# A change to a kernel

A Trainium2 kernel in raw Bass. Each change is traced through the code before it is run; then its result is given, and at the end why.

## The inputs

From the reference program:

~~~python
D_MODEL = 1024
BATCH = 1
SEQ = 256
DEPTH = 1
MEM_LEN = 256
HEAD_DIM = 64
N_HEADS = D_MODEL // HEAD_DIM
N_KV_GROUPS = 4
HEADS_PER_GROUP = N_HEADS // N_KV_GROUPS
CMP_BLOCK = 32
CMP_STRIDE = 16
SEL_BLOCK = 64
SEL_TOP_N = 16
WINDOW = 512
Q_BLOCK = 128
SEL_Q_CHUNK = 16
CONV_CH = D_MODEL
CONV_WIDTH = 31
X_HEADS = 4
X_HEAD_DIM = D_MODEL // X_HEADS
D_FF = int(math.ceil(8 * D_MODEL / 3 / 256)) * 256
REL_BUCKETS = 32
REL_MAX_DIST = 128
EPS = 1e-6
SPLIT_SIZES = (
    2 * CONV_CH,
    N_HEADS * HEAD_DIM,
    N_KV_GROUPS * HEAD_DIM,
    N_KV_GROUPS * HEAD_DIM,
    N_KV_GROUPS * HEAD_DIM,
    N_KV_GROUPS * HEAD_DIM,
    N_KV_GROUPS * HEAD_DIM,
    N_KV_GROUPS * HEAD_DIM,
    3 * N_HEADS,
    D_MODEL,
    D_MODEL,
)
N_IN = sum(SPLIT_SIZES)
SPLIT_POINTS = tuple(int(v) for v in np.cumsum(SPLIT_SIZES)[:-1])
D_MIX = D_MODEL
D_A = D_MIX // 2
D_B = D_MIX - D_A
A_GROUPS = 8
A_GROUP_DIM = D_A // A_GROUPS
CHUNK = 128
B_HEADS = 8
N_KEYS = 128
def setup_inputs(seed=0):
    out = dict(first_inputs(seed))
    for name, value in second_inputs(seed + 1).items():
        if name != "x":
            out[name + "_2"] = value
    return out
def setup_inputs(seed=0):
    import zlib
    import numpy as np
    out = dict(_drawn_inputs(seed))
    spreads = {}
    factors = {'norm_mix_g': 3.104,
     'conv_ln_g': 2.726,
     'norm_x_g': 6.649,
     'ln_v_g_2': 10.55,
     'ln_v_b_2': 9.861,
     'b_spatial_2': 10.412,
     'out_norm_a_g_2': 10.774,
     'out_norm_b_g_2': 10.305,
     'norm2_g_2': 9.936,
     'final_norm_g_2': 8.178,
     'conv_dw_b': 3.234,
     'conv_ln_b': 4.726,
     'norm_ffn_g': 4.305}
    for name, (base, spread) in spreads.items():
        noise = np.random.default_rng([zlib.crc32(name.encode()), seed]).standard_normal(out[name].shape)
        drawn = base * np.exp(spread * noise) if base else spread * noise
        out[name] = __import__('jax').numpy.asarray(drawn.astype(out[name].dtype))
    for name, factor in factors.items():
        out[name] = (out[name] * factor).astype(out[name].dtype)
    return out
~~~

## The kernel

This version passes the check below. Parts that the changes do not touch are left out, as marked.

~~~python
from contextlib import ExitStack
import math
import numpy as np
import concourse.bass as bass
from concourse import mybir
F32 = mybir.dt.float32
F32R = mybir.dt.float32r
U32 = mybir.dt.uint32
ALU = mybir.AluOpType
ACT = mybir.ActivationFunctionType
AX = mybir.AxisListType.X
P = 128
S = 256
TT = S // P
SHIFTS = 16
D = 1024
KC = D // P
RING = 4
EPS = 1e-6
NEG = -1e30
# ... lines 21 to 28 left out
H2, HD2 = 8, 64
# ... lines 30 to 45 left out
(G_MIX, G_X, G_FFN, G_FINAL, G_NORM1, G_NORM2, CONV_B, CONV_LNG, CONV_LNB, G_OUT2, G_BOTH) = range(11)
def build(nc, stream, xT_d, memT_d, cols_d, dw_d, onehot_d, relb_d, pos_d, w1_d, w2_d, ident_d, iota_d,
          lnv_d, rope_d, wsT_d, bs_d, lc_d, skT_d, fg_d, out_d):
    ctx = ExitStack()
    with ctx:
# ... lines 51 to 57 left out
        a_hi = sb("operand_hi", [P, KC, S], F32R)
        a_lo = sb("operand_lo", [P, KC, S], F32R)
# ... lines 60 to 62 left out
        ident = sb("ident", [P, P])
# ... lines 64 to 106 left out
        cols = at(32568, 11, KC)
# ... lines 108 to 116 left out
        q2, k2, v2 = (at(8192 + 1024 * n, TT, 512) for n in range(3))
# ... lines 118 to 122 left out
        qk2T = at(13824, 2, 4, S)
        lc = at(15872, TT, S)
        mix = at(16384, 2, TT, 512)
        tmpA = at(18432, TT, 512)
        tmpB = at(19456, TT, 512)
        prob2 = at(20480, 2, 512)
        pT2 = at(21504, 8, 512)
# ... lines 130 to 155 left out
        bank = [ctx.enter_context(nc.psum_tensor(f"bank{b}", [P, 512], F32)) for b in range(8)]
# ... lines 157 to 161 left out
        bank_free = [sem(f"bank_free{b}") for b in range(8)]
# ... lines 163 to 175 left out
        opnd_hi = sem("opnd_hi")
# ... lines 177 to 220 left out
        s2 = sem("s2")
        s2_biased = sem("s2_biased")
        s2_exp = sem("s2_exp")
        p2t = sem("p2t")
        o2 = sem("o2")
        mix_ready = sem("mix_ready")
        mix_t = sem("mix_t")
        mix_split = sem("mix_split")
# ... lines 229 to 245 left out
        U = FIRST
        (O_MEM, O_MIX, O_CONV, O_Y, O_X, O_XO, O_FFN, O_2, O_MIX2, O_PEER, O_EXP) = range(11)
# ... lines 248 to 285 left out
        def _(pe):
            def take(b, name=None):
                if uses[b]:
                    pe.wait_ge(bank_free[b], uses[b])
                uses[b] += 1
                if name is not None:
                    filled[name] = (b, uses[b])
            def drained(*banks):
                for b in banks:
                    pe.wait_ge(bank_free[b], uses[b])
# ... lines 296 to 319 left out
            def row_unit(u0, j, b, first=None):
                s = (u0 + j) % RING
                unit(u0 + j)
                for k in range(2):
                    c = 2 * j + k
                    if first is not None:
                        chunk_ready(first, c)
                    n0 = slice(k * 512, (k + 1) * 512)
                    for t in range(TT):
                        t0 = slice(t * P, (t + 1) * P)
                        o = bank[b + t][:, :]
                        pe.matmul(o, a_hi[:, c, t0], w_hi[:, s, n0], start=c == 0, stop=False)
                        pe.matmul(o, a_hi[:, c, t0], w_lo[:, s, n0], start=False, stop=False)
                        m = pe.matmul(o, a_lo[:, c, t0], w_hi[:, s, n0], start=False, stop=c == KC - 1)
                m.then_inc(unit_done, 1)
            def operand(k):
                if k in FROM_PSUM:
                    drained(4, 5, 6, 7)
# ... lines 338 to 379 left out
            drained(0)
            take(2, "kcmp")
            pe.matmul(bank[2][:, 0:G * NCMP], w2[0:HD, 0, :], cmid[0:HD, 0, :], start=True, stop=True).then_inc(cmp_o, 1)
            drained(1)
# ... lines 384 to 388 left out
            drained(*range(8))
# ... lines 390 to 441 left out
            for t in range(TT):
                t0 = slice(t * P, (t + 1) * P)
                take(4 + t, ("gates", t))
                for c in range(KC):
# ... lines 446 to 449 left out
                    m = pe.matmul(o, a_lo[:, c, t0], w_hi[:, s, n0], start=False, stop=c == KC - 1)
            m.then_inc(unit_done, 1)
            project_rows(U["v"], 6, "v")
            drained(4, 5)
# ... lines 454 to 465 left out
            drained(0, 1)
            pe.matmul(bank[0][:, 0:S], ones[:], csum, start=True, stop=True).then_inc(conv_sum, 1)
            for n in range(GATE_UNITS, 16):
                if n == GATE_UNITS + 1:
                    take(1, "cvar")
# ... lines 471 to 475 left out
            def rows_out(u, n, xh, xl, name, landed_bank):
                unit(u)
                if n == 0:
                    for b in range(4):
                        take(b, (name, b))
                for c in range(KC):
                    c0 = slice(c * P, (c + 1) * P)
# ... lines 483 to 496 left out
            def x_scores(h):
                for k in range(2):
                    emptied(pe, ("xq", 2 * h + k))
                take(6, ("xs", h))
# ... lines 501 to 505 left out
            def x_transposes(h):
                pe.wait_ge(xs_scaled, h + 1)
                take(7, ("xpt", h))
                for kt in range(2):
                    for t in range(TT):
                        m = pe.transpose(bank[7][:, kt * S + t * P:kt * S + (t + 1) * P],
                                         xprob[:, h % 2, t * S + kt * P:t * S + (kt + 1) * P], ident[:])
                m.then_inc(xpt, 1)
            def x_values(h):
                b0 = 4 if h else 2
                emptied(pe, ("xpt", h))
                drained(b0, b0 + 1)
                if h >= 2:
                    pe.wait_ge(xo_ready, 2 * h)
                for k in range(2):
                    d0 = h * XHD + k * P
                    for kt in range(2):
                        m = pe.matmul(bank[b0 + k][:, 0:S], vx[:, kt, d0:d0 + P], xpT[:, h % 2, kt * S:(kt + 1) * S],
                                      start=kt == 0, stop=kt == 1)
                    m.then_inc(xo_done, 1)
            def x_out(n):
                pe.wait_ge(xo_ready, max(n + 1, 2))
                xh, xl = (h_hi, h_lo) if n < 2 else (a_hi, a_lo)
# ... lines 529 to 556 left out
            def ffn_up(u, slot, b, free, first=None):
# ... lines 558 to 560 left out
                for c in range(KC):
                    c0 = slice(c * P, (c + 1) * P)
                    if first is not None:
                        chunk_ready(first, c)
                    m = three(bank[b][:, 0:S], w_hi[:, slot, c0], w_lo[:, slot, c0], a_hi[:, c, :], a_lo[:, c, :],
                              c == 0, c == KC - 1)
                m.then_inc(unit_done, 1)
            def ffn_down(u, slot, f, par, first=False, last=False):
                pe.wait_ge(lo_ready, u + 1)
                pe.wait_ge(hid_ready, f + 1)
                for c in range(KC):
                    c0 = slice(c * P, (c + 1) * P)
# ... lines 573 to 589 left out
            for b in range(4):
                take(b, ("ffn", b))
# ... lines 592 to 607 left out
            def rotated_transposes(n):
                pe.wait_ge(roped, n + 1)
                for half in range(2):
                    take(6 + half, ("qk", n, half))
                    for j in range(2):
                        c = 2 * half + j
                        for t in range(TT):
                            src = (q2, k2)[n][:, t, c * P:(c + 1) * P]
                            m = pe.transpose(bank[6 + half][:, j * S + t * P:j * S + (t + 1) * P], src, ident[:])
                    m.then_inc(qk_t, 1)
            rotated_transposes(0)
            project_rows(U["ua"], 4, "ua")
            rotated_transposes(1)
            pe.wait_ge(ln2, TT)
            pe.wait_ge(const2_in, 96)
            for t in range(TT):
                take(t, ("mixed", t))
                for g in range(8):
# ... lines 626 to 648 stand in the diff
                        emptied(pe, ("v2", t))
                take(b, ("o2", h))
                for t in range(TT):
                    for kt in range(2):
                        m = pe.matmul(bank[b][:, t * HD2:(t + 1) * HD2], pT2[:, h, kt * S + t * P:kt * S + (t + 1) * P],
                                      v2[:, kt, h * HD2:(h + 1) * HD2], start=kt == 0, stop=kt == 1)
# ... lines 655 to 692 stand in the diff
                emptied(pe, ("wq2", hp))
                take(b, ("sk", hp))
                for t in range(TT):
                    m = pe.matmul(bank[b][:, t * NK:(t + 1) * NK], qq[:, hp, t * P:(t + 1) * P], skT[:, hp % 2, :],
                                  start=True, stop=True)
                m.then_inc(sk_s, 1)
            for n in range(2 * PH):
                project_cols(U["wq2"] + n, 4 + n % 2, ("wq2", n), O_PEER if n == 0 else None)
                if n == 1:
# ... lines 702 to 705 left out
                if n == 2:
                    for t in range(TT):
                        for half in range(2):
                            b = 2 * t + half
                            take(b)
                            for j in range(4):
                                pe.matmul(bank[b][:, j * P:(j + 1) * P], xT[:, 4 * half + j, t * P:(t + 1) * P], ident[:],
                                          start=j == 0, stop=False, skip_group_check=True)
            subkey_scores(2 * PH - 1)
            def expert_up(u, slot, b, free, first=None):
                pe.wait_ge(lo_ready, u + 1)
                pe.wait_ge(bank_free[b], free)
                for c in range(KC):
                    c0 = slice(c * P, (c + 1) * P)
                    if first is not None:
                        chunk_ready(first, c)
                    m = three(bank[b][:, 0:S], w_hi[:, slot, c0], w_lo[:, slot, c0], a_hi[:, c, :], a_lo[:, c, :],
# ... lines 723 to 732 left out
            for t in range(TT):
                pe.wait_ge(routed, t + 1)
                take(6 + t, ("route", t))
                for n in range(3):
                    m = pe.transpose(bank[6 + t][:, n * P:(n + 1) * P], pick[:, n, t, :], ident[:])
# ... lines 738 to 759 left out
            def expert_down(u, slot, n, par, last=False):
                pe.wait_ge(lo_ready, u + 1)
                pe.wait_ge(ehid_ready, n + 1)
                for t in range(TT):
                    t0 = slice(t * P, (t + 1) * P)
                    for half in range(2):
                        n0 = slice(half * 512, (half + 1) * 512)
# ... lines 767 to 780 left out
        def _(pool):
# ... lines 782 to 785 left out
            pool.dma_start(cols[:, 0:10, :], cols_d).then_inc(consts_in, 16)
            pool.dma_start(ident[:], ident_d).then_inc(consts_in, 16)
# ... lines 788 to 811 left out
            for kv, (name, src) in enumerate((("kc", kcT), ("vc", vcT))):
                for j in range(2):
                    emptied(pool, (name, j))
                for odd in range(2):
                    r = slice(odd * HD, (odd + 1) * HD)
# ... lines 817 to 823 left out
            for hh in range(NH):
# ... lines 825 to 827 left out
                for b in range(3):
                    for t in range(TT):
                        n0, n1 = [(0, P), (P, 384)][t] if b < 2 else (t * NCMP, (t + 1) * NCMP)
                        v = prob[:, s, 384 * b + n0:384 * b + n1]
                        ins = pool.tensor_scalar(v, v, rinv[:, s, 2 * b + t:2 * b + t + 1], 1.0, ALU.mult, ALU.mult)
# ... lines 833 to 844 left out
            for h in range(XH):
                pool.wait_ge(xs_rinv, h + 1)
                emptied(pool, ("xs", h))
                for t in range(TT):
                    v = xprob[:, h % 2, t * S:(t + 1) * S]
                    ins = pool.tensor_scalar(v, v, rinv[:, h % 2, t:t + 1], 1.0, ALU.mult, ALU.mult)
                ins.then_inc(xs_scaled, 1)
            pool.wait_ge(norm_sum, 3)
            for dst, src in ((wsT, wsT_d), (rope, rope_d), (bs, bs_d), (lc, lc_d), (skT, skT_d), (iota, iota_d)):
# ... lines 854 to 858 left out
            for n in range(BLOCKS):
# ... lines 860 to 862 left out
                for j in range(TB):
                    token = slice(n * TB + j, n * TB + j + 1)
# ... lines 865 to 869 left out
        def _(act):
            rounded, seq = [0], [0]
            def hi(u, slot):
# ... lines 873 to 875 left out
                act.activation(w_hi[:, slot, :], raw[:, slot, :], ACT.Copy).then_inc(hi_ready, 1)
            def hi_to(n):
                for u in range(rounded[0], min(n, UNITS)):
                    hi(u, u % RING)
                rounded[0] = max(rounded[0], n)
# ... lines 881 to 887 left out
            def copy_cols(name, n, dst, scale=1.0, func=ACT.Copy):
                from_unit(U[name] + n)
                b, _ = filled[(name, n)]
                act.activation(dst, bank[b][:, 0:S], func, scale=scale).then_inc(bank_free[b], 1)
            def copy_rows(name, first, dst, scale=1.0, func=ACT.Copy):
                from_unit(first + 3)
                for t in range(TT):
                    b, _ = filled[(name, t)]
                    act.activation(dst[t], bank[b][:, :], func, scale=scale).then_inc(bank_free[b], 1)
# ... lines 897 to 908 left out
            def operand(k, source, ready, first=0, scale=None):
                hi_to(FIRST_USE[k] + RING - 1)
                act.wait_ge(unit_done, FIRST_USE[k]) if FIRST_USE[k] else None
                for c in range(KC):
                    ready(c)
                    act.activation(a_hi[:, c, :], source(c), ACT.Copy, scale=1.0 if scale is None else scale(c))\
                       .then_inc(opnd_hi, 1)
# ... lines 916 to 920 left out
            for half in range(2):
                act.wait_ge(mem_in[half], 16)
                for c in range(half * KC // 2, (half + 1) * KC // 2):
                    act.activation(a_hi[:, c, :], hf[:, c, :], ACT.Copy).then_inc(opnd_hi, 1)
# ... lines 925 to 931 left out
            act.activation(brow[0:NH, 0:S], bank[2][0:NH, 0:S], ACT.Copy).then_inc(bank_free[2], 1)
# ... lines 933 to 986 left out
            def gate_copy(n, b=7):
                act.wait_ge(unit_done, U["gattn"] + n + 1)
                dst = gatt[:, n, :] if n < KC else gcon[:, n - KC, :]
                act.activation(dst, bank[b][:, 0:S], ACT.Copy).then_inc(bank_free[b], 1)
            def probs_out(hh):
# ... lines 992 to 995 left out
                for b in range(2):
                    act.activation(pT[:, s, b, :], bank[4 + b][:, :], ACT.Copy).then_inc(bank_free[4 + b], 1)
            for pair in range(NH // 2):
# ... lines 999 to 1001 left out
                if gate_unit(2 * pair) is not None:
                    hi_to(U["gattn"] + gate_unit(2 * pair) + RING)
# ... lines 1004 to 1010 left out
                if gate_unit(2 * pair + 1) is not None:
                    hi_to(U["gattn"] + gate_unit(2 * pair + 1) + RING)
# ... lines 1013 to 1017 left out
            def late_gate(n):
                hi_to(U["gattn"] + n + RING)
# ... lines 1020 to 1026 left out
            for c in range(KC):
                act.wait_ge(conv_ln, c + 1)
                act.activation(sq[:, c, :], hf[:, c, :], ACT.Silu, bias=cols[:, CONV_LNB, c:c + 1]).then_inc(conv_act, 1)
# ... lines 1030 to 1035 left out
            for i, (kind, n) in enumerate(PWOUT):
                hi_to(U["pwout"] + i + RING)
                if kind == 1 and n + 2 < KC or i == 1 or i == 2:
# ... lines 1039 to 1042 left out
                    act.activation(h_hi[:, k % 2, :], hf[:, k, :], ACT.Copy).then_inc(opnd_hi, 1)
            def tail_operand(name, k, gain, released):
                act.wait_ge(unit_done, FIRST_USE[k] - 1)
                for c in range(KC):
# ... lines 1047 to 1049 left out
                    act.activation(a_hi[:, c, :], xT[:, c, :], ACT.Copy, scale=cols[:, gain, c:c + 1]).then_inc(opnd_hi, 1)
# ... lines 1051 to 1062 left out
            def x_copy(h):
# ... lines 1064 to 1066 left out
                act.activation(xpT[:, h % 2, :], bank[7][:, :], ACT.Copy).then_inc(bank_free[7], 1)
            def x_hi(h):
                for k in range(2):
                    c = 2 * h + k
                    act.wait_ge(xo_done, c + 1)
                    dst = h_hi if h == 0 else a_hi
                    act.activation(dst[:, c, :], bank[(4 if h else 2) + k][:, 0:S], ACT.Copy).then_inc(opnd_hi, 1)
            q0, o0 = U["xq"] + RING + 1, U["xo"] + RING + 1
            hi_to(q0 + 1)
            norm(N_X)
            hi_to(q0 + 2)
            x_exp(0)
            hi_to(q0 + 4)
            x_copy(0)
            x_exp(1)
            hi_to(q0 + 5)
            x_hi(0)
            hi_to(q0 + 6)
            x_copy(1)
            x_exp(2)
            hi_to(o0)
# ... lines 1088 to 1090 left out
            hi_to(o0 + 1)
            x_hi(2)
            hi_to(o0 + 2)
            x_copy(3)
            hi_to(o0 + 3)
            x_hi(3)
            hi_to(U["ffn"] + RING - 1)
# ... lines 1098 to 1102 left out
            def ffn_hi(par, f):
                act.wait_ge(ffn_prod, f + 1)
                act.activation(h_hi[:, par, :], act2[:, par, :], ACT.Copy).then_inc(hid_hi, 1)
# ... lines 1106 to 1123 left out
            hi_to(u + RING)
            ffn_silu(1, n0[2] + 1 + f // 2)
            hi_to(u + 1 + RING)
            ffn_hi(1, f)
            hi_to(U["va"] + RING - 1)
            tail_operand("ffn", O_2, G_BOTH, None)
            hi_to(U["va"] + 3 + RING)
# ... lines 1131 to 1135 left out
            def copy_scaled(name, dst, col, func=ACT.Copy):
                from_unit(U[name] + 3)
                for t in range(TT):
                    b, _ = filled[(name, t)]
                    act.activation(dst[:, t, :], bank[b][:, :], func, scale=col[:, t:t + 1]).then_inc(bank_free[b], 1)
            norm(N_2, 7)
            copy_scaled("va", va, pcol, ACT.Gelu_apprx_tanh)
            hi_to(U["q2"] + 1 + RING)
# ... lines 1144 to 1146 left out
            def rotated_copies(n):
                for half in range(2):
                    act.wait_ge(qk_t, 2 * n + half + 1)
                    act.activation(qk2T[:, n, 2 * half:2 * half + 2, :].rearrange("p a b -> p (a b)"), bank[6 + half][:, :],
                                   ACT.Copy).then_inc(bank_free[6 + half], 1)
            rotated_copies(0)
            copy_scaled("ua", ua, pcol, ACT.Gelu_apprx_tanh)
            rotated_copies(1)
            def exp2(h):
                s = h % 2
                act.wait_ge(s2_biased, h + 1)
                for t in range(TT):
                    v = prob2[:, s, t * S:(t + 1) * S]
# ... lines 1160 to 1188 stand in the diff
            rcol = sums[:, 1, 0:TT]
            def subkey_copy(hp):
                act.wait_ge(sk_s, hp + 1)
                b, _ = filled[("sk", hp)]
                act.activation(sc[:, :, hp, :], bank[b][:, 0:S].rearrange("p (t k) -> p t k", t=TT), ACT.Copy)\
                   .then_inc(bank_free[b], 1)
            for j in range(2 * PH):
                copy_cols("wq2", j, qq[:, j, :])
                if j == 1:
# ... lines 1198 to 1215 left out
            for t in range(TT):
                act.activation(pick[:, 2, t, :], pick[:, 2, t, :], ACT.Exp, scale=rcol[:, t:t + 1]).then_inc(c_exp, 1)
            for t in range(TT):
                act.wait_ge(route_t, t + 1)
                act.activation(routeT[:, :, t * P:(t + 1) * P], bank[6 + t][:, 0:384].rearrange("p (a b) -> p a b", a=3), ACT.Copy)\
# ... lines 1221 to 1226 left out
            def hidden_hi(n, par):
                act.activation(h_hi[:, par, :], wall[:, bass.ds(n, 1), :].rearrange("p a t -> p (a t)"), ACT.Copy)\
# ... lines 1229 to 1270 left out
            def fin_std(t):
                act.wait_ge(stat_ready, TT + 3 + t)
                act.activation(rinv[:, 0, t:t + 1], rinv[:, 0, t:t + 1], ACT.Sqrt, bias=eps[:, 0:1], scale=1.0 / D).then_inc(stat_std, 1)
# ... lines 1274 to 1280 left out
        def _(dve):
            split_done, seq = [0], [0]
            def lo(u, slot):
                dve.wait_ge(hi_ready, u + 1)
                dve.tensor_tensor(w_lo[:, slot, :], raw[:, slot, :], w_hi[:, slot, :].bitcast(F32), ALU.subtract)\
                   .then_inc(lo_ready, 1)
            def lo_to(n):
                for u in range(split_done[0], min(n, UNITS)):
                    lo(u, u % RING)
                split_done[0] = max(split_done[0], n)
# ... lines 1291 to 1300 left out
            def normed(n, gain, dst):
                rstd(("norm", n))
                for c in range(KC):
                    dve.scalar_tensor_tensor(dst[:, c, :], xT[:, c, :], cols[:, gain, c:c + 1], std[:], ALU.mult, ALU.mult)\
                       .then_inc(norm_out, 1)
            def scaled_rest(k, gain):
                lo_to(FIRST_USE[k] + RING - 1)
                for c in range(KC):
                    dve.wait_ge(opnd_hi, KC * k + c + 1)
                    dve.scalar_tensor_tensor(a_lo[:, c, :], xT[:, c, :], cols[:, gain, c:c + 1], a_hi[:, c, :].bitcast(F32),
                                             ALU.mult, ALU.subtract).then_inc(opnd_ready, 1)
            def operand_rest(k, source):
                lo_to(FIRST_USE[k] + RING - 1)
                h0 = KC * k
                for c in range(KC):
                    dve.wait_ge(opnd_hi, h0 + c + 1)
                    dve.tensor_tensor(a_lo[:, c, :], source(c), a_hi[:, c, :].bitcast(F32), ALU.subtract)\
# ... lines 1318 to 1325 left out
            for half in range(2):
                for c in range(half * KC // 2, (half + 1) * KC // 2):
                    dve.wait_ge(opnd_hi, c + 1)
                    dve.tensor_tensor(a_lo[:, c, :], hf[:, c, :], a_hi[:, c, :].bitcast(F32), ALU.subtract).then_inc(opnd_ready, 1)
# ... lines 1330 to 1334 left out
            dve.tensor_tensor(cols[:, G_BOTH, :], cols[:, G_FINAL, :], cols[:, G_NORM1, :], ALU.mult)
            dve.memset(mean2[:, :, 0], 1.0 / D)
            dve.scalar_tensor_tensor(mean2[:, :, 1], cols[:, G_FINAL, :], 1.0 / D, cols[:, G_FINAL, :], ALU.mult, ALU.mult)
# ... lines 1338 to 1342 left out
            def glu(j):
# ... lines 1344 to 1346 left out
                dve.tensor_tensor(vconv[:, j, CONV_W - 1:], bank[b][:, 0:S], act2[:, j % 2, :], ALU.mult)\
                   .then_inc(bank_free[b], 1)
                emptied(dve, ("uconv", 2 * j))
            def tap(n):
# ... lines 1351 to 1353 left out
                if k == 0:
                    ins = dve.tensor_scalar(cacc[:, c, :], v, w, cols[:, CONV_B, c:c + 1], ALU.mult, ALU.add)
                else:
                    dve.wait_ge(taps, n - 1)
                    ins = dve.scalar_tensor_tensor(cacc[:, c, :], v, w, cacc[:, c, :], ALU.mult, ALU.add)
# ... lines 1359 to 1371 left out
            def nsa_bias(hh):
# ... lines 1373 to 1393 left out
                dve.tensor_scalar(mx[:, s, :], mx[:, s, :], -1.0, None, ALU.mult).then_inc(biased, 1)
            def nsa_scale(hh):
# ... lines 1396 to 1400 left out
                dve.tensor_tensor(r3, r3, gates[:, :, hh, :], ALU.mult).then_inc(scale_ready, 1)
# ... lines 1402 to 1440 left out
            for c in range(KC):
                dve.tensor_tensor(cacc[:, c, :], cacc[:, c, :], bank[0][:, 0:S], ALU.subtract).then_inc(conv_cent, 1)
# ... lines 1443 to 1454 left out
            def mixed_chunk(j):
# ... lines 1456 to 1459 left out
                dve.tensor_tensor(cacc[:, j, :], bank[b][:, 0:S], gcon[:, j, :], ALU.mult).then_inc(bank_free[b], 1)
                emptied(dve, ("pw", j))
                dve.tensor_tensor(hf[:, j, :], cacc[:, j, :], qT[:, j, :], ALU.add).then_inc(y_ready, 1)
            def mixed_rest(j):
                dve.wait_ge(opnd_hi, KC * O_Y + j + 1)
                dve.tensor_tensor(h_lo[:, j % 2, :], hf[:, j, :], h_hi[:, j % 2, :].bitcast(F32), ALU.subtract).then_inc(y_split, 1)
# ... lines 1466 to 1482 left out
            def rest_bank(name, b, k, gain):
                emptied(dve, (name, b))
                for c in (2 * b, 2 * b + 1):
                    dve.wait_ge(opnd_hi, KC * k + c + 1)
                    dve.scalar_tensor_tensor(a_lo[:, c, :], xT[:, c, :], cols[:, gain, c:c + 1], a_hi[:, c, :].bitcast(F32),
                                             ALU.mult, ALU.subtract).then_inc(opnd_ready, 1)
# ... lines 1489 to 1501 left out
            def x_evict(j):
                from_unit(U["xq"] + j)
                b, _ = filled[("xq", j)]
                dve.scalar_tensor_tensor(qT[:, j, :], bank[b][:, 0:S], XHD ** -0.5, std[:], ALU.mult, ALU.mult)\
                   .then_inc(bank_free[b], 1)
            def x_max(h):
# ... lines 1508 to 1510 left out
                dve.tensor_scalar(mx[:, s, 0:TT], mx[:, s, 0:TT], -1.0, None, ALU.mult).then_inc(xs_max, 1)
# ... lines 1512 to 1516 left out
            def x_lo(h):
                for k in range(2):
                    c = 2 * h + k
                    dve.wait_ge(opnd_hi, KC * O_XO + c + 1)
                    xh, xl = (h_hi, h_lo) if h == 0 else (a_hi, a_lo)
                    dve.tensor_tensor(xl[:, c, :], bank[(4 if h else 2) + k][:, 0:S], xh[:, c, :].bitcast(F32), ALU.subtract)\
# ... lines 1523 to 1554 left out
            def ffn_pre(u, par):
                dve.wait_ge(unit_done, u + 1)
                dve.tensor_tensor(act2[:, par, :], bank[4 + 2 * par][:, 0:S], std[:], ALU.mult)\
                   .then_inc(bank_free[4 + 2 * par], 1)
            def ffn_gate(u, par, f, n):
                dve.wait_ge(unit_done, u + 2)
                dve.tensor_tensor(gate[:, par, :], bank[5 + 2 * par][:, 0:S], std[:], ALU.mult)\
# ... lines 1562 to 1564 left out
                dve.tensor_tensor(act2[:, par, :], gate[:, par, :], act2[:, par, :], ALU.mult).then_inc(ffn_prod, 1)
            def hidden_rest(par, hi_sem, ready, n):
                dve.wait_ge(hi_sem, n)
                dve.tensor_tensor(h_lo[:, par, :], act2[:, par, :], h_hi[:, par, :].bitcast(F32), ALU.subtract)\
# ... lines 1569 to 1596 left out
            after(dve.tensor_scalar(pcol, bank[6][:, 0:2 * TT:2], EPS, EPS * EPS, ALU.mult, ALU.add))
            b, _ = filled[("cols", N_2)]
            dve.tensor_tensor(pcol, bank[6][:, 1:2 * TT:2], pcol, ALU.add).then_inc(bank_free[b], 1)
            emptied(dve, ("cols", N_2))
# ... lines 1601 to 1604 left out
            dve.tensor_scalar(pcolq, pcol, HD2 ** -0.5, None, ALU.mult).then_inc(col_std, 1)
            rstd(("norm", N_2))
            for c in range(KC):
                dve.scalar_tensor_tensor(xT[:, c, :], xT[:, c, :], cols[:, G_FINAL, c:c + 1], std[:], ALU.mult, ALU.mult)
# ... lines 1609 to 1617 left out
            for t in range(TT):
                after(dve.tensor_scalar(va[:, t, :], va[:, t, :], stat[:, 2 * t:2 * t + 1], stat[:, 2 * t + 1:2 * t + 2],
                                        ALU.subtract, ALU.mult))
                after(dve.tensor_tensor(va[:, t, :], va[:, t, :], lnv[:, 0, :], ALU.mult))
# ... lines 1622 to 1624 left out
            def rotate(name, rows, t):
# ... lines 1626 to 1630 left out
                for k, dst in enumerate((tmpA, tmpB)):
                    ins = dve.tensor_tensor(dst[:, t, :].rearrange("p (a b) -> p a b", b=32), x3,
                                            rope[:, t, k, :].unsqueeze(1).to_broadcast([P, 16, 32]), ALU.mult)
                after(ins)
                after(dve.tensor_tensor(xh[:, :, 0, :], ca[:, :, 0, :], sa[:, :, 1, :], ALU.subtract))
# ... lines 1636 to 1640 left out
            for name, rows, beside in (("q2", q2, "k2"), ("k2", k2, "ua")):
                lo_to(U[beside] + RING)
                rotate(name, rows, 0)
                lo_to(U[beside] + 1 + RING)
                rotate(name, rows, 1)
                lo_to(U[beside] + 2 + RING)
                lo_to(U[beside] + 3 + RING)
            def bias2(h):
                s = h % 2
                dve.wait_ge(s2, h + 1)
# ... lines 1651 to 1666 stand in the diff
                                            rinv8[:, h, t:t + 1], None, ALU.mult)
                ins.then_inc(bank_free[b], 1)
                emptied(dve, ("o2", h))
            def spatial_gate(t):
                emptied(dve, ("ua", t))
                dve.wait_ge(mixed, t + 1)
                for g in range(8):
                    g0 = slice(g * 64, (g + 1) * 64)
                    ins = dve.scalar_tensor_tensor(mix[:, 0, t, g0], bank[t][:, g0], bs[:, g:g + 1], ua[:, t, g0],
                                                   ALU.add, ALU.mult)
                ins.then_inc(bank_free[t], 1)
                emptied(dve, ("mixed", t))
            def mix_squares(half):
                for t in range(TT):
                    n = 4 + 2 * half + t
                    after(dve.tensor_tensor_reduce(tmpA[:, t, :], mix[:, half, t, :], mix[:, half, t, :], 1.0 / 512, 0.0, ALU.mult,
                                                   ALU.add, stat[:, n:n + 1]))
                dve.tensor_copy(stat[:, 20 + half:21 + half], stat[:, 5 + 2 * half:6 + 2 * half]).then_inc(stat_ready, 1)
            def mix_scaled(half):
                dve.wait_ge(stat_std, 2 + half)
                after(dve.reciprocal(stat[:, 4 + 2 * half:6 + 2 * half], stat[:, 4 + 2 * half:6 + 2 * half]))
                for t in range(TT):
# ... lines 1689 to 1726 stand in the diff
            rcol = sums[:, 1, 0:TT]
            emptied(dve, ("cols", N_PEER))
            dve.reciprocal(rcol, rcol).then_inc(col_std, 1)
            def top16(x, values, places, spare):
                after(dve.max(values[:, 0:8], x))
                dve.max_index(places[:, 0:8], values[:, 0:8], x)
                after(dve.match_replace(spare, values[:, 0:8], x, -3.4e38))
                after(dve.max(values[:, 8:16], spare))
                after(dve.max_index(places[:, 8:16], values[:, 8:16], spare))
# ... lines 1736 to 1757 left out
            dve.tensor_tensor(pick[:, 2, :, :].rearrange("p t (h k) -> p (t h) k", k=TOPK), cval,
                              cval[:, :, 0:1].to_broadcast([P, TT * PH, TOPK]), ALU.subtract).then_inc(c_sub, 1)
# ... lines 1760 to 1763 left out
            for t in range(TT):
                for k in range(2):
# ... lines 1766 to 1769 left out
                    after(dve.tensor_tensor(prod, eq.rearrange("p (h k) j -> p h k j", h=PH),
                                            idxf[:, t, :, k, :].unsqueeze(2).to_broadcast([P, PH, TOPK, TOPK]), ALU.mult))
# ... lines 1772 to 1777 left out
            for t in range(TT):
                w3 = pick[:, 2, t, :].rearrange("p (h k) -> p h k", k=TOPK)
                dve.tensor_tensor(w3, w3, psm[:, t * PH:(t + 1) * PH].unsqueeze(2).to_broadcast([P, PH, TOPK]), ALU.mult)\
# ... lines 1781 to 1784 left out
            def build_hots(n):
# ... lines 1786 to 1788 left out
                for j in range(TB):
                    token = slice(n * TB + j, n * TB + j + 1)
                    ins = dve.tensor_scalar(row_hot[q][j], iota_k[:], routeT[:, 0, token], routeT[:, 2, token], ALU.is_equal, ALU.mult)
                ins.then_inc(hot_ready, 1)
            def gate_block(n):
                q, done, tokens = n % 2, EARLY + n, slice(n * TB, (n + 1) * TB)
# ... lines 1795 to 1797 left out
                dve.tensor_tensor(v, w[:, 0:done, :], v, ALU.mult)
                dve.tensor_copy(wall[:, done:NEXP, tokens], w[:, done:NEXP, :]).then_inc(bank_free[6 + q], 1)
            def gate_tile(n):
# ... lines 1801 to 1804 left out
                dve.tensor_tensor(v, bank[4 + q][:, 0:TB * (n + 1)], v, ALU.mult).then_inc(bank_free[4 + q], 1)
            def hidden_lo(n, par):
                dve.wait_ge(ehid_hi, n + 1)
                dve.tensor_tensor(h_lo[:, par, :], wall[:, bass.ds(n, 1), :].rearrange("p a t -> p (a t)"),
                                  h_hi[:, par, :].bitcast(F32), ALU.subtract).then_inc(ehid_ready, 1)
# ... lines 1810 to 1835 left out
            for t in range(TT):
# ... lines 1837 to 1840 left out
                for half in range(2):
                    n0 = slice(half * 512, (half + 1) * 512)
                    ins = dve.scalar_tensor_tensor(fin[:, t, n0], bank[2 * t + half][:, :], rinv[:, 0, t:t + 1], fg[:, n0], ALU.mult, ALU.mult)
# ... lines 1844 to 1856 left out
def kernel(**inputs):
# ... lines 1858 to 1886 left out
    cols = np.stack([chunks(v)[:, :, 0] for v in (
# ... lines 1888 to 1895 left out
    lc = np.where(seen > 0, np.log(np.maximum(seen, 1)), NEG).astype(np.float32).reshape(TT, P, S).transpose(1, 0, 2)
    inv = (1.0 / (np.float32(10000.0) ** (np.arange(0, HD2, 2, dtype=np.float32) / np.float32(HD2)))).astype(np.float32)
    ang = np.arange(S, dtype=np.float32)[:, None] * inv[None, :]
    rope = np.stack([np.cos(ang), np.sin(ang)], axis=1).astype(np.float32).reshape(TT, P, 2, 32).transpose(1, 0, 2, 3)
    host = {
        "stream": stream, "xT": chunks(a["x"][0].T), "memT": chunks(a["mem"][0].T), "cols": cols,
        "dw": chunks(a["conv_dw_w"][0].T), "onehot": onehot, "relb": a["rel_bias"][:, heads],
        "pos": a["cmp_pos"][0].transpose(0, 2, 1), "w1": a["cmp_w1"][0].reshape(2, CMP_BLOCK // 2, P, HD).transpose(0, 2, 1, 3).reshape(2, P, -1), "w2": a["cmp_w2"][0],
        "ident": np.eye(P, dtype=np.float32), "iota": np.tile(np.arange(P, dtype=np.float32), (P, 1)),
# ... lines 1905 to 1917 left out
~~~

## The check

Each version is built for the chip and then run in the instruction-level simulator with its race detector on. The run must end, and the outputs must be finite and agree with the reference within bounds. A version can fail by a data race, a semaphore race, a deadlock, NaN or inf, wrong values, a read of memory that it has not written, or a refusal by the build. The simulator fills memory that was never written with NaN and refuses most reads of bytes that still belong to an earlier tile.

## Change 1, to the kernel above

~~~diff
--- before.py
+++ after.py
@@ -626,23 +626,28 @@
                     m = pe.matmul(bank[t][:, g * 64:(g + 1) * 64], wsT[:, g, :], va[:, t, g * 64:(g + 1) * 64], start=True, stop=True)
                 m.then_inc(mixed, 1)
             drained(6, 7)
-            def scores2(h):
-                r, c = slice((h % 2) * HD2, (h % 2 + 1) * HD2), h // 2
-                take(4, ("s2", h))
+            def scores2(pair):
+                for h in (2 * pair, 2 * pair + 1):
+                    take(4 + h % 2, ("s2", h))
                 for t in range(TT):
-                    m = pe.matmul(bank[4][:, t * S:(t + 1) * S], qk2T[r, 0, c, t * P:(t + 1) * P], qk2T[r, 1, c, :],
-                                  start=True, stop=True)
-                m.then_inc(s2, 1)
-            def transposes2(h):
-                pe.wait_ge(s2_exp, h + 1)
-                take(5, ("p2t", h))
-                for kt in range(2):
-                    for t in range(TT):
-                        m = pe.transpose(bank[5][:, kt * S + t * P:kt * S + (t + 1) * P],
-                                         prob2[:, h % 2, t * S + kt * P:t * S + (kt + 1) * P], ident[:])
-                m.then_inc(p2t, 1)
+                    for h in (2 * pair, 2 * pair + 1):
+                        r = slice((h % 2) * HD2, (h % 2 + 1) * HD2)
+                        m = pe.matmul(bank[4 + h % 2][:, t * S:(t + 1) * S], qk2T[r, 0, pair, t * P:(t + 1) * P], qk2T[r, 1, pair, :],
+                                      start=True, stop=True)
+                        if t == TT - 1:
+                            m.then_inc(s2, 1)
+            def transposes2(pair):
+                for h in (2 * pair, 2 * pair + 1):
+                    b = 6 + h % 2
+                    pe.wait_ge(s2_exp, h + 1)
+                    take(b, ("p2t", h))
+                    for kt in range(2):
+                        for t in range(TT):
+                            m = pe.transpose(bank[b][:, kt * S + t * P:kt * S + (t + 1) * P],
+                                             prob2[:, h % 2, t * S + kt * P:t * S + (kt + 1) * P], ident[:])
+                    m.then_inc(p2t, 1)
             def values2(h):
-                b = 6 + h % 2
+                b = 4 + h % 2
                 emptied(pe, ("p2t", h))
                 if h == 0:
                     for t in range(TT):
@@ -655,38 +660,38 @@
                 m.then_inc(o2, 1)
             def mix_transposes(half):
                 pe.wait_ge(mix_ready, TT * (half + 1))
-                for c in range(4 * half, 4 * half + 4):
-                    drained(c)
+                drained(6, 7)
+                if half:
+                    pe.wait_ge(mix_split, 4)
+                for c in range(4):
                     for t in range(TT):
-                        m = pe.transpose(bank[c][:, t * P:(t + 1) * P], mix[:, c // 4, t, (c % 4) * P:(c % 4 + 1) * P], ident[:])
-                    m.then_inc(mix_t, 1)
+                        m = pe.transpose(bank[6 + c // 2][:, (c % 2) * S + t * P:(c % 2) * S + (t + 1) * P],
+                                         mix[:, half, t, c * P:(c + 1) * P], ident[:])
+                    if c % 2:
+                        m.then_inc(mix_t, 1)
             def mix_out(n):
-                pe.wait_ge(mix_split, max(n + 1, 4))
+                pe.wait_ge(mix_split, n + 1)
                 rows_out(U["wout2"] + n, n, a_hi[:, n, :], a_lo[:, n, :], "wout2", wout2_bank)
             scores2(0)
             for t in range(TT):
                 take(2 + t, ("v2", t))
+            for j in range(4):
+                row_unit(U["v2"], j, 2)
+                if j < 3:
+                    scores2(j + 1)
+                transposes2(j)
             for h in range(4):
-                row_unit(U["v2"], h, 2)
-                scores2(h + 1)
-                transposes2(h)
-            values2(0)
-            values2(1)
-            scores2(5)
-            values2(2)
-            transposes2(4)
-            values2(3)
+                values2(h)
             mix_transposes(0)
-            for h in range(5, H2):
-                mix_out(h - 5)
-                if h + 1 < H2:
-                    scores2(h + 1)
-                transposes2(h)
-                values2(h - 1)
-            values2(H2 - 1)
-            mix_out(3)
+            values2(4)
+            values2(5)
+            mix_out(0)
+            values2(6)
+            values2(7)
+            mix_out(1)
+            mix_out(2)
             mix_transposes(1)
-            for n in range(4, 8):
+            for n in range(3, 8):
                 mix_out(n)
             def subkey_scores(hp):
                 b = 6 + hp % 2
@@ -1160,29 +1165,32 @@
                     ins = act.activation(v, v, ACT.Exp, bias=mx[:, s, t:t + 1], accum_out=sums[:, s, t:t + 1])
                 ins.then_inc(s2_exp, 1)
             def probs_copy(h):
+                b = 6 + h % 2
                 act.wait_ge(p2t, h + 1)
-                act.activation(pT2[:, h, :], bank[5][:, :], ACT.Copy).then_inc(bank_free[5], 1)
+                act.activation(pT2[:, h, :], bank[b][:, :], ACT.Copy).then_inc(bank_free[b], 1)
             def mix_hi(half):
-                for c in range(4 * half, 4 * half + 4):
-                    act.wait_ge(mix_t, c + 1)
-                    act.activation(a_hi[:, c, :], bank[c][:, 0:S], ACT.Copy, scale=cols[:, G_OUT2, c:c + 1]).then_inc(opnd_hi, 1)
+                for c in range(4):
+                    k = 4 * half + c
+                    act.wait_ge(mix_t, 2 * half + c // 2 + 1)
+                    act.activation(a_hi[:, k, :], bank[6 + c // 2][:, (c % 2) * S:(c % 2 + 1) * S], ACT.Copy,
+                                   scale=cols[:, G_OUT2, k:k + 1]).then_inc(opnd_hi, 1)
             exp2(0)
-            for h in range(4):
-                hi_to(U["v2"] + h + 1 + RING)
-                probs_copy(h)
-                exp2(h + 1)
+            exp2(1)
+            for j in range(3):
+                hi_to(U["v2"] + j + 1 + RING)
+                for h in (2 * j, 2 * j + 1):
+                    probs_copy(h)
+                for h in (2 * j + 2, 2 * j + 3):
+                    exp2(h)
             copy_scaled("v2", v2, pcol)
-            exp2(5)
-            probs_copy(4)
             row_std(stat[:, 4:6], TT + 1)
+            probs_copy(6)
+            probs_copy(7)
+            hi_to(U["v2"] + 4 + RING)
             mix_hi(0)
-            for h in range(5, H2):
-                hi_to(U["wout2"] + h - 5 + 1 + RING)
-                if h + 1 < H2:
-                    exp2(h + 1)
-                probs_copy(h)
+            hi_to(U["wout2"] + 1 + RING)
             row_std(stat[:, 6:8], TT + 2)
-            hi_to(U["wout2"] + 3 + 1 + RING)
+            hi_to(U["wout2"] + 3 + RING)
             mix_hi(1)
             hi_to(U["wq2"] + RING - 1)
             tail_operand("wout2", O_PEER, G_NORM2, KC - 1)
@@ -1651,16 +1659,16 @@
                 if h >= 2:
                     dve.wait_ge(p2t, h - 1)
                 for t in range(TT):
-                    ins = dve.tensor_tensor_reduce(prob2[:, s, t * S:(t + 1) * S], bank[4][:, t * S:(t + 1) * S], lc[:, t, :],
+                    ins = dve.tensor_tensor_reduce(prob2[:, s, t * S:(t + 1) * S], bank[4 + s][:, t * S:(t + 1) * S], lc[:, t, :],
                                                    1.0, -3e38, ALU.add, ALU.max, mx[:, s, t:t + 1])
-                ins.then_inc(bank_free[4], 1)
+                ins.then_inc(bank_free[4 + s], 1)
                 emptied(dve, ("s2", h))
                 dve.tensor_scalar(mx[:, s, 0:TT], mx[:, s, 0:TT], -1.0, None, ALU.mult).then_inc(s2_biased, 1)
             def inverse_sums(h):
                 dve.wait_ge(s2_exp, h + 1)
                 after(dve.reciprocal(rinv8[:, h, :], sums[:, h % 2, 0:TT]))
             def values_scaled(h):
-                b = 6 + h % 2
+                b = 4 + h % 2
                 dve.wait_ge(o2, h + 1)
                 for t in range(TT):
                     ins = dve.tensor_scalar(mix[:, 1, t, h * HD2:(h + 1) * HD2], bank[b][:, t * HD2:(t + 1) * HD2],
@@ -1689,38 +1697,40 @@
                     dve.tensor_scalar(mix[:, half, t, :], mix[:, half, t, :], stat[:, 4 + 2 * half + t:5 + 2 * half + t], None, ALU.mult)\
                        .then_inc(mix_ready, 1)
             def mix_lo(half):
-                for c in range(4 * half, 4 * half + 4):
-                    dve.wait_ge(opnd_hi, KC * O_MIX2 + c + 1)
-                    dve.scalar_tensor_tensor(a_lo[:, c, :], bank[c][:, 0:S], cols[:, G_OUT2, c:c + 1], a_hi[:, c, :].bitcast(F32),
-                                             ALU.mult, ALU.subtract).then_inc(mix_split, 1)
+                for c in range(4):
+                    k = 4 * half + c
+                    dve.wait_ge(opnd_hi, KC * O_MIX2 + k + 1)
+                    dve.scalar_tensor_tensor(a_lo[:, k, :], bank[6 + c // 2][:, (c % 2) * S:(c % 2 + 1) * S], cols[:, G_OUT2, k:k + 1],
+                                             a_hi[:, k, :].bitcast(F32), ALU.mult, ALU.subtract).then_inc(mix_split, 1)
+            spatial_gate(0)
             bias2(0)
-            for h in range(4):
-                lo_to(U["v2"] + h + RING)
-                bias2(h + 1)
-                inverse_sums(h)
-                if h in (0, 1):
-                    spatial_gate(h)
-                if h == 2:
+            bias2(1)
+            for j in range(4):
+                lo_to(U["v2"] + j + RING)
+                if j == 0:
+                    spatial_gate(1)
+                if j == 1:
                     mix_squares(0)
-            lo_to(U["wout2"] + RING)
+                for h in (2 * j, 2 * j + 1):
+                    inverse_sums(h)
+                if j < 3:
+                    for h in (2 * j + 2, 2 * j + 3):
+                        bias2(h)
             values_scaled(0)
-            bias2(5)
-            inverse_sums(4)
             mix_scaled(0)
             for h in (1, 2, 3):
                 values_scaled(h)
+            lo_to(U["wout2"] + RING)
             mix_lo(0)
-            for h in range(5, H2):
-                lo_to(U["wout2"] + h - 5 + 1 + RING)
-                if h + 1 < H2:
-                    bias2(h + 1)
-                inverse_sums(h)
-                values_scaled(h - 1)
-            values_scaled(H2 - 1)
+            for h in (4, 5):
+                values_scaled(h)
+            lo_to(U["wout2"] + 1 + RING)
+            for h in (6, 7):
+                values_scaled(h)
             mix_squares(1)
+            lo_to(U["wout2"] + 2 + RING)
+            mix_scaled(1)
             lo_to(U["wout2"] + 3 + RING)
-            mix_scaled(1)
-            lo_to(U["wout2"] + 3 + 1 + RING)
             mix_lo(1)
             tail_rest("wout2", wout2_bank, O_PEER, G_NORM2)
             after(dve.tensor_copy(iota_k[:], iota))
~~~

### Trace

1. Hunks in order.
 - PE `scores2(pair)`: even head to bank 4, odd head to bank 5, interleaved over `t`; `s2` is incremented at the last `t` of each head.
 - PE `transposes2(pair)`: banks 6 and 7, `p2t`. `values2`: banks 4/5 instead of 6/7.
 - PE `mix_transposes`: banks 6/7 with two chunks per bank, `mix_t` once per bank (4 in all instead of 8), and a `mix_split` 4 wait for half 1. `mix_out(n)` waits `mix_split` n+1.
 - PE sequence: reordered into a four-trip loop, then values, transposes and output units.
 - ACT: `probs_copy` and `mix_hi` follow the banks; `exp2` runs in pairs; `hi_to` calls move.
 - DVE: `bias2` reads bank 4+s, `values_scaled` bank 4+h%2, `mix_lo` banks 6/7; `spatial_gate(0)` comes first; `lo_to` calls move.

2. Operands of `scores2`. Head h uses rows (h%2)*64 and column chunk h//2 = `pair`, as before. Heads 0 and 1 sit on different row tiles, and the Trainium skill (PSUM) forbids two row tiles writing one bank at once. Here the banks are 4 and 5, so they are disjoint. Does `s2` keep head order? At t=1 the even matmul increments, then the odd; matmuls complete in program order (skill, TensorE), so `s2 >= h+1` covers head h's two matmuls. Closed. Every matmul has `start=True, stop=True`, and nothing accumulates across t.

3. Counts for banks 4 and 5. The previous users are `ua` t=0,1 (`project_rows(U["ua"], 4, "ua")`), freed by ACT `copy_scaled`. Bank 4 then takes s2 0,2,4,6 and o2 0,2,4,6. Its frees are `ins.then_inc(bank_free[4 + s], 1)` in `bias2`, then `values_scaled` on `bank_free[b]` with b=4+h%2. Bank 5 is the same for odd heads. Every `take` waits for the preceding free, so increments from ACT and DVE cannot mix.
 Banks 6 and 7: `drained(6, 7)` after the rotated transposes, then p2t 0,2,4,6 and 1,3,5,7, freed by `probs_copy` on the same b. Counts agree.

4. First trips of the pair loop. PE: `scores2(0)`, row_unit 0, `scores2(1)` needing `bias2(0)` and `bias2(1)`, then `transposes2(0)` needing `exp2(0)` and `exp2(1)`. DVE: `spatial_gate(0)` needs `ua` emptied and `mixed` 1, both supplied before `scores2(0)`; then both biases. ACT: `exp2(0)`, `exp2(1)`, then `hi_to(U["v2"] + 1 + RING)`, whose last unit reuses the slot of v2+0.
 Is lo(v2+0) available for row_unit 0? The preceding rotation loop runs `lo_to(U[beside] + 3 + RING)` with beside "ua"; if v2 follows ua by four units, that reaches v2+2. The table of U is left out; nothing printed contradicts it. No cycle.

5. Middle trip j=1. `scores2(2)` needs `bias2(2)` and `bias2(3)`, which wait `p2t` 1 and 2, supplied by `transposes2(0)`, earlier on PE. `transposes2(1)` needs banks 6/7 freed by `probs_copy(0)`/`(1)`, which ACT runs before `exp2(2)`. Last trip j=3: no scores; `transposes2(3)` needs `probs_copy(4)`, `(5)` and `exp2(6)`, `(7)`, all inside ACT's j=2 trip. Its `hi_to(U["v2"]+3+RING)` waits for unit v2+2, already past on PE. Closed.

6. Double-buffered `prob2`, `sums`, `mx`. Can `bias2(h+2)` overwrite `mx[:, s]` while `exp2(h)` reads it? DVE runs `inverse_sums(h)`, which waits `s2_exp` h+1, before `bias2(h+2)`. Can `exp2(h+2)` overwrite sums before the reciprocal? It waits `s2_biased` h+3, issued after `after(dve.reciprocal(...))`. `prob2` is guarded by `dve.wait_ge(p2t, h - 1)`. All closed.

7. Values. `values2(0)` waits p2t 0 and v2 emptied; ACT runs `copy_scaled("v2")` after its loop. Take of bank 4 waits `bias2(6)`. `values2(2)` waits `values_scaled(0)`, and `values2(3)` waits `values_scaled(1)`, which stands after DVE `mix_scaled(0)`. That waits `stat_std` 2, from `row_std` at `stat_ready` 3, supplied by `mix_squares(0)` in DVE trip j=1. ACT's `row_std` stands ahead of `probs_copy(6)` and needs only earlier work. No cycle.

8. `spatial_gate(0)` is now earlier. It writes `mix[:, 0, 0]`, words 16384 up; `lc` ends at 16384 and `tmpA` begins at 18432, so neither overlaps. `bs` is covered by PE's `wait_ge(const2_in, 96)` ahead of `mixed`. `mix_squares(0)` follows both gates, each ending in `emptied(dve, ("mixed", t))`. Closed.

9. Mix half 0. `drained(6, 7)` waits `probs_copy(6)`, `(7)`. Chunks 0,1 go to bank 6 and 2,3 to bank 7; `mix_t` becomes 1 and 2; `mix_hi` waits 1,1,2,2. ACT therefore starts bank 6 only after PE has left it. `a_hi` is overwritten after the v2 row units, which precede on PE. `mix_split` 4 guards the second round.
 Half 1: `mix_t` waits 3,3,4,4 against counts 3 and 4; k=4..7 in `a_hi` and `cols`. `mix_out(7)` waits `mix_split` 8, so later takes of 6/7 by `subkey_scores` come after all uncounted reads.

10. Bank sharing in step 9. After `opnd_hi` for chunk 0, DVE `mix_lo` reads bank 6 columns 0:256 while ACT may read bank 6 columns 256:512 for chunk 1. Formerly chunks had separate banks. Does anything order the two? No: ACT does not wait on `mix_split`. The Trainium skill (PSUM) says ScalarE-read with VectorE-read on one bank and quadrant raises `PSUM_COLLISION` on hardware. The bytes are disjoint and both are reads, so no value can be stale from ordering alone. Whether the simulator's detector reports read against read is not shown. This stays an open risk.

11. Output units and slot waits. `mix_out(0)` takes banks 0 to 3, freed by the spatial gates and the v2 copies. DVE `lo_to(wout2+RING)` needs ACT `hi_to(v2+4+RING)`, given wout2 = v2+4; it stands before `mix_hi(0)`. `lo_to(wout2+1+RING)` needs unit wout2 done, and `mix_out(0)` needs only `mix_split` 1 and `values2(5)`'s take from `values_scaled(3)`. `values2(6)` waits `values_scaled(4)`, after `mix_lo(0)`, not behind `lo_to(wout2+1+RING)`. ACT `row_std` waits `mix_squares(1)`, which stands before `lo_to(wout2+2+RING)`. `hi_to(wout2+3+RING)` needs units wout2+1 and wout2+2, and `mix_out(1)`, `mix_out(2)` precede `mix_transposes(1)`. Then `mix_hi(1)`, `mix_lo(1)`, and `mix_out(3)` whose unit lets `hi_to(U["wq2"] + RING - 1)` continue. No cycle.

12. Weighing. Counts, order and indices close. The riskiest new access is DVE and ACT reading halves of bank 6 or 7 together; the values are protected by `dve.wait_ge(opnd_hi, ...)` and `pe.wait_ge(mix_split, 4)`, but the bank conflict is not excluded. The forecast is a pass, with a reported PSUM bank conflict as the main alternative.

Verdict before the run: it passes the check (chance of passing: 66 in 100).

### Result

The version failed with a data race.

~~~text
PsumBankConflict: PSUM bank conflict (core 0): DVE READ(bank6) and the earlier Activation READ(bank6) both use PSUM bank 6, partitions 0-31, and nothing orders them: the earlier instruction is Activation instruction #595 and engine DVE is only synchronized with Activation instructions through #594.
Prior Instruction I-7762 : ACT Activation wait:S[mix_t]>=1 out=[dt.float32r@operand_hi_set+256:[[2048, 128], [1, 256]]] in=[dt.float32@bank6_set+256:[[512, 128], [1, 256]], 0, dt.float32@arena_set+32641:[[32768, 128], [1, 1]], 0] func=ActivationFunctionType.Copy  update:S[opnd_hi]++1
Current Instruction I-10349 : DVE TensorScalarPtr wait:S[opnd_hi]>=65 out=[dt.float32r@operand_lo_set:[[2048, 128], [1, 256]]] in=[dt.float32@bank6_set:[[512, 128], [1, 256]], dt.float32@arena_set+32640:[[32768, 128], [1, 1]], dt.float32@operand_hi_set:[[2048, 128], [1, 256]]] op0=AluOpType.mult reverse0=False op1=AluOpType.subtract reverse1=False apply_transpose=False is_tensor_scalar_addr=False is_scalar_tensor_tensor=True is_tensor_tensor_scan=False negate_second_output=False  update:S[mix_split]++1
~~~

## Trying a fix

Step 10 found this pair: ACT I-7762 reads bank 6 at +256 for chunk 1, while DVE I-10349 in `mix_lo` waits only `opnd_hi` 65, chunk 0. Waiting for each bank's second chunk, 66 or 68, and likewise in half 1, orders the engines.

~~~diff
--- before.py
+++ after.py
@@ -1700,5 +1700,5 @@
                 for c in range(4):
                     k = 4 * half + c
-                    dve.wait_ge(opnd_hi, KC * O_MIX2 + k + 1)
+                    dve.wait_ge(opnd_hi, KC * O_MIX2 + k - k % 2 + 2)
                     dve.scalar_tensor_tensor(a_lo[:, k, :], bank[6 + c // 2][:, (c % 2) * S:(c % 2 + 1) * S], cols[:, G_OUT2, k:k + 1],
                                              a_hi[:, k, :].bitcast(F32), ALU.mult, ALU.subtract).then_inc(mix_split, 1)
~~~

The waits become 66, 66, 68, 68 and 70, 70, 72, 72, so DVE opens bank 6 or 7 only after both ACT reads of it. `mix_hi` issues its four copies without waiting for DVE, so no cycle appears. `mix_split` 4 still covers the second round of transposes, and 8 the later takes. A fault in half 1 or the tail, hidden until now, is the remaining risk; a pass is likely. Chance of passing: 88 in 100.

The patched version passed the check.

The run confirms that with the waits at the bank's second chunk the check passes, both halves and the tail included; the patched version was not run on a chip. The patch cures the fault: it adds the missing order between the two readers. It gives up just the overlap of DVE's first-chunk read with ACT's second-chunk read in one bank, which the rule forbids. The single expression serves both halves, and banks 6 and 7 stay packed.

## Why change 1 failed

The rule is in the message and on the PSUM page cited in step 10: two engines on one bank and quadrant must be ordered, reads included, disjoint columns too. Before the change, `bank[c][:, 0:S]` gave each chunk its own bank, so a wait for that chunk's increment ordered both readers. A chip would be exposed: that page measured ScalarE-read with VectorE-read raising `PSUM_COLLISION` and returning wrong data. Overlap in this kernel on a chip: not run.

The trace in hindsight. Step 10 found the exact pair, stated the collision rule, and established that ACT does not wait on `mix_split`. It then discounted the finding: "no value can be stale from ordering alone" and "Whether the simulator's detector reports read against read is not shown." The page it cites says that colliding readers mostly get wrong data, so harmless reads were assumed against the cited rule; and the result reports this PSUM bank conflict between two reads as a data race. Step 12 turned an unordered pair into a pass. Its claim that "the values are protected by `dve.wait_ge(opnd_hi, ...)`" is false: the count of a bank's first chunk leaves ACT's read of the second chunk unordered with DVE's read, and colliding readers get wrong values. `pe.wait_ge(mix_split, 4)` holds back only PE's second round. Counting `opnd_hi` per bank instead of per chunk would have shown the wait for each bank's first chunk one increment short; the patched version raises that wait by one.

Step 9's `mix_split` wait orders the half-1 writes after DVE's half-0 reads, but says nothing of ACT against DVE within a half. Step 2 stands: the row-tile rule is kept there, with banks 4 and 5 distinct.

To carry over. When a change packs two chunks into one PSUM bank that two of TensorE, ScalarE and VectorE access, check that every pair of accesses by different engines to the same bank and 32-partition quadrant is ordered, one way or the other, whatever the columns; reads against reads conflict.
